# A change to a kernel

A Trainium2 kernel in raw Bass for eight cores. Each change is traced through the code before it is run; then its result is given, and at the end why.

## The inputs

From the reference program:

~~~python
D_MODEL = 1024
BATCH = 1
SEQ = 1024
DEPTH = 1
DEC_BATCH = 1
DEC_SEQ = 512
PAST_LEN = 128
GRID_W = 64
HEAD_DIM = 64
ATTN_HEADS = 8
ATTN_KV_HEADS = 2
ATTN_GROUP = ATTN_HEADS // ATTN_KV_HEADS
ATTN_WIDTH = ATTN_HEADS * HEAD_DIM
KV_WIDTH = ATTN_KV_HEADS * HEAD_DIM
Q_BLOCK = 128
ROPE_THETA = 10000.0
RWKV_HEADS = 8
RWKV_HEAD = 64
RWKV_WIDTH = RWKV_HEADS * RWKV_HEAD
DECAY_LORA = 64
AAA_LORA = 64
GATE_LORA = 128
N_DIR = 2
LNX_EPS = 64e-5
N_BRANCH = 2
D_FF = ((-(-8 * D_MODEL // 3) + 255) // 256) * 256
NORM_EPS = 1e-6
OFF_Q = 0
OFF_K = OFF_Q + ATTN_WIDTH
OFF_V = OFF_K + KV_WIDTH
OFF_R = OFF_V + KV_WIDTH
OFF_RK = OFF_R + RWKV_WIDTH
OFF_RV = OFF_RK + RWKV_WIDTH
OFF_WD = OFF_RV + RWKV_WIDTH
OFF_AD = OFF_WD + N_DIR * DECAY_LORA
OFF_GD = OFF_AD + N_DIR * AAA_LORA
OFF_GATE = OFF_GD + GATE_LORA
IN_COLS = OFF_GATE + N_BRANCH * D_MODEL
SHIFT_COLS = OFF_GATE - OFF_R
kernel_name = "hybrid_axial_gqa_rwkv7_bidir_encoder"
_drawn_inputs = setup_inputs
def setup_inputs(seed: int = 0) -> dict:
    key = jax.random.key(seed)
    ks = jax.random.split(key, 32)
    nrm = lambda k, shape, s: jax.random.normal(k, shape, jnp.float32) * s
    gain = lambda k, shape: 1.0 + 0.05 * jax.random.normal(k, shape, jnp.float32)
    L = DEPTH
    return {
        "x_prompt": nrm(ks[0], (BATCH, SEQ, D_MODEL), 1.0),
        "x_sample": nrm(ks[1], (DEC_BATCH, DEC_SEQ, D_MODEL), 1.0),
        "ln_mix_pre": gain(ks[2], (L, D_MODEL)),
        "ln_mix_post": gain(ks[3], (L, D_MODEL)),
        "ln_ffn_pre": gain(ks[4], (L, D_MODEL)),
        "ln_ffn_post": gain(ks[5], (L, D_MODEL)),
        "w_in": nrm(ks[6], (L, D_MODEL, IN_COLS), D_MODEL ** -0.5),
        "q_gain": gain(ks[7], (L, HEAD_DIM)),
        "k_gain": gain(ks[8], (L, HEAD_DIM)),
        "shift_mu": jax.random.uniform(ks[9], (L, SHIFT_COLS), jnp.float32),
        "w0": jax.random.uniform(ks[10], (L, N_DIR, RWKV_WIDTH), jnp.float32, -6.0, 0.0),
        "w_up": nrm(ks[11], (L, N_DIR, DECAY_LORA, RWKV_WIDTH), 0.5 * DECAY_LORA ** -0.5),
        "a0": nrm(ks[12], (L, N_DIR, RWKV_WIDTH), 0.2),
        "a_up": nrm(ks[13], (L, N_DIR, AAA_LORA, RWKV_WIDTH), 0.2 * AAA_LORA ** -0.5),
        "g_up": nrm(ks[14], (L, GATE_LORA, RWKV_WIDTH), GATE_LORA ** -0.5),
        "k_k": 0.85 + nrm(ks[15], (L, RWKV_WIDTH), 0.05),
        "k_a": gain(ks[16], (L, RWKV_WIDTH)),
        "r_k": nrm(ks[17], (L, RWKV_HEADS, RWKV_HEAD), 0.1),
        "lnx_w": gain(ks[18], (L, RWKV_WIDTH)),
        "lnx_b": nrm(ks[19], (L, RWKV_WIDTH), 0.01),
        "w_branch": nrm(ks[20], (L, N_BRANCH, ATTN_WIDTH, D_MODEL), ATTN_WIDTH ** -0.5),
        "w_out": nrm(ks[21], (L, D_MODEL, D_MODEL), D_MODEL ** -0.5),
        "w_ffn_in": nrm(ks[22], (L, D_MODEL, 2 * D_FF), D_MODEL ** -0.5),
        "w_ffn_out": nrm(ks[23], (L, D_FF, D_MODEL), D_FF ** -0.5),
    }
def setup_inputs(seed=0):
    import zlib
    import numpy as np
    out = dict(_drawn_inputs(seed))
    spreads = {}
    factors = {'q_gain': 8.0, 'k_gain': 8.0, 'w_up': 2.75, 'lnx_b': 26.205, 'k_k': 3.248, 'lnx_w': 3.169}
    for name, (base, spread) in spreads.items():
        noise = np.random.default_rng([zlib.crc32(name.encode()), seed]).standard_normal(out[name].shape)
        drawn = base * np.exp(spread * noise) if base else spread * noise
        out[name] = __import__('jax').numpy.asarray(drawn.astype(out[name].dtype))
    for name, factor in factors.items():
        out[name] = (out[name] * factor).astype(out[name].dtype)
    return out
~~~

## The kernel

This version passes the check below. Parts that the changes do not touch are left out, as marked.

~~~python
from contextlib import ExitStack
import numpy as np
import concourse.bass as bass
from concourse import mybir
F32 = mybir.dt.float32
F32R = mybir.dt.float32r
ALU = mybir.AluOpType
ACT = mybir.ActivationFunctionType
AX = mybir.AxisListType
P = 128
CORES = 8
D = 1024
KD = D // P
N_PROMPT, N_SAMPLE = 1024, 512
TB = 256
NB = N_PROMPT // TB
NPRE = NB - 1
PRE = NPRE * TB
N = PRE + TB
HALO = TB + 2
CB = TB // P
SLOTS_PRE = PRE // P
NCH = N // P
HD = 64
# ... lines 25 to 27 left out
WIDTH = HEADS * HD
KW = WIDTH // P
PAIRS = KW
D_FF = 2816
KF = D_FF // P
# ... lines 33 to 45 left out
class Arena:
    def __init__(self, nc, ctx, tag):
        self.nc, self.ctx, self.tag = nc, ctx, tag
    def sb(self, name, shape, dt=F32):
        return self.ctx.enter_context(self.nc.sbuf_tensor(f"{self.tag}_{name}", list(shape), dt))
    def ps(self, name, shape=(P, 512), dt=F32):
        return self.ctx.enter_context(self.nc.psum_tensor(f"{self.tag}_{name}", list(shape), dt))
def product(pe, out, w, x, kt, start=True, stop=True):
# ... lines 54 to 60 left out
        self.sem, self.at, self.ends, n = sem, {}, [], 0
# ... lines 62 to 95 left out
        self.ln = [a.sb(name, [P, KD]) for name in self.NORMS]
# ... lines 97 to 109 left out
def preparation(a, sem, kind, const, scaled, at, uT, wd_s, ad_s, gd_s, lora_ready, stored, bonus_s=None, gt_s=None, lent=None):
# ... lines 111 to 113 left out
    W = 2 * TB if OWN else PRE
    par_s, rkh_s, ka1_s, sel_s, hs_s, id_s, ones_s = (
# ... lines 116 to 122 left out
    if OWN:
        sq_s, er_s = lent["sq"], a.sb("er", [P, W])
    else:
        sq_s = kd_s
# ... lines 127 to 179 left out
        done = lambda ins, name: act_prep.done(ins, u, name)
# ... lines 181 to 191 left out
                act.wait_ge(dve_prep.sem, dve_prep.value(u - 1, "before"))
# ... lines 193 to 253 left out
        done = lambda ins, name: dve_prep.done(ins, u, name)
# ... lines 255 to 312 left out
            done(dve.tensor_tensor(sig_s[:, 0:w], cum_s[:, 0:w], sig_s[:, 0:w], ALU.subtract), "before")
# ... lines 314 to 342 left out
    def pe_piece(pe, u, piece):
        done = lambda ins, name: pe_prep.done(ins, u, name)
# ... lines 345 to 383 left out
        if piece == 10 and OWN:
            pe.wait_ge(dve_prep.sem, dve_prep.value(u, "rb"))
            act_did("g")
            done(pe.matmul(PR[:, 2 * TB:3 * TB], hs_s[:, :], sq_s[:, 0:TB], start=True, stop=True), "sumrb")
    def finished(eng):
# ... lines 389 to 395 stand in the diff
        sem = lambda name: ctx.enter_context(nc.semaphore("pr_" + name))
        QK, QUARTERS = 2, KD // 2
        BANKS = 6
        h_hi, h_lo = (a.sb(n, [P, KD, NB, HALO], F32R) for n in ("h_hi", "h_lo"))
        rms = a.sb("rms", [P, NB, HALO])
        ln_s = const.ln[0]
        mu_s, mu1, muh = (a.sb(n, [P, NB_IN]) for n in ("mu", "mu1", "muh"))
        eps_s = a.sb("eps", [P, 1])
        w_s = [a.sb(f"w{i}", [P, KD * P]) for i in range(2)]
        w_hi = [a.sb(f"whi{i}", [P, KD, P], F32R) for i in range(2)]
        w_lo = [a.sb(f"wlo{i}", [P, KD, P], F32R) for i in range(2)]
# ... lines 407 to 409 left out
        RING = 3
        sq_s = z_s[:, :, :, :].rearrange("p i g n -> p (i g n)")[:, 0:RING * QK * HALO].rearrange(
            "p (r k n) -> p r k n", r=RING, k=QK)
        u_ps = [a.ps(f"u_ps{i}") for i in range(BANKS)]
        ones_in, const_in, par_ready = sem("ones_in"), sem("const_in"), sem("par_ready")
        par_in, x_in = sem("par_in"), [sem(f"x_in{i}") for i in range(QUARTERS)]
        squares, sums, stds, rstds = sem("squares"), sem("sums"), sem("stds"), sem("rstds")
        h_hi_ready, h_lo_ready, mu_ready = sem("h_hi_ready"), sem("h_lo_ready"), sem("mu_ready")
        w_loaded = [sem(f"w_loaded{i}") for i in range(2)]
        w_hi_ready, w_lo_ready = sem("w_hi_ready"), sem("w_lo_ready")
# ... lines 420 to 425 stand in the diff
        products_to = lambda b: at_product[b, NB - 1] + 1
        split_view = lambda tile: tile[:, :].rearrange("p (k n) -> p k n", k=KD)
        z_of = lambda b: {B_WD: wd_s, B_AD: ad_s, B_K: k_att}.get(b)
        STORED = [b for b in range(NB_IN) if z_of(b) is None]
        def z_tile(b):
            tile = z_s[:, b % 2, :, :] if z_of(b) is None else z_of(b).rearrange("p (g n) -> p g n", g=NB)
            return tile[:, first(b):NB, :]
        def wait_stored(eng, b):
            eng.wait_ge(z_stored[b % 2], 16 * sum(i % 2 == b % 2 for i in STORED if i <= b))
        def wait_lora(pe):
            pe.wait_ge(const_in, const.LOADED)
            pe.wait_ge(tanh_done, 1)
            pe.wait_ge(mixed, B_AD + 1)
        pre = preparation(Arena(nc, ctx, "pp"), lambda name: ctx.enter_context(nc.semaphore("pp_" + name)), "pre",
                          const, scaled, at, uT, wd_s, ad_s, None, wait_lora, wait_stored)
        x_s = pre.work[:, 0:KD * HALO].rearrange("p (i k n) -> p i k n", i=QUARTERS, k=QK)
# ... lines 442 to 455 left out
        with nc.Block() as block:
            @block.sync
            def _(sp):
                def load(b):
                    if b >= 2:
                        sp.wait_ge(w_lo_ready, b - 1)
                    sp.dma_start(w_s[b % 2][:, :], at["w_in"][b]).then_inc(w_loaded[b % 2], 16)
                def begin(b, g):
# ... lines 464 to 469 stand in the diff
                        if b in B_Q:
                            place = uT[B_Q[0]][:, B_Q.index(b) * TB:(B_Q.index(b) + 1) * TB]
                        sp.dma_start(place, z_tile(b)).then_inc(z_stored[b % 2], 16)
                sp.dma_start(const.ones[:, :], at["ones"]).then_inc(ones_in, 16)
                for tile, src in ((ln_s, at["ln_mix_pre"]), (mu_s, at["mu"])):
                    sp.dma_start(tile[:, :], src).then_inc(par_in, 16)
                for g in range(NB):
                    for i in range(QUARTERS):
                        if g:
                            sp.wait_ge(h_lo_ready, KD * (g - 1) + QK * (i + 1))
                            sp.wait_ge(squares, QUARTERS * (g - 1) + i + 1)
                        sp.dma_start(x_s[:, i, :, :], at["xT"][g][:, i * QK:(i + 1) * QK, :]).then_inc(x_in[i], 16)
                    if g == 0:
                        load(0)
                        const.load(sp, at, const_in)
                        pre.sync_start(sp)
                load(1)
# ... lines 487 to 492 stand in the diff
                    if g == NB - 1:
                        u = u_s[b % 2][:, first(b):NB, :]
                        pool.wait_ge(u_scaled, products_to(b))
                        if b:
                            pool.wait_ge(mixed, b)
                        pool.tensor_tensor(t_s[:, first(b):NB, :], u[:, :, 0:TB], u[:, :, 2:HALO], ALU.add).then_inc(neighbours, 1)
                for g in range(NB):
                    for i in range(QUARTERS):
                        n = g * QUARTERS + i
                        pool.wait_ge(x_in[i], 16 * (g + 1))
                        if n >= RING:
                            pool.wait_ge(sums, n - RING + 1)
                        pool.tensor_tensor(sq_s[:, n % RING, :, :], x_s[:, i, :, :], x_s[:, i, :, :], ALU.mult).then_inc(squares, 1)
                walk(nothing, end, lambda u, i: pre.pool(pool, u, i))
            @block.scalar
            def _(act):
                def split(b):
# ... lines 510 to 512 left out
                    act.activation(w_hi[b % 2][:, :, :], split_view(w_s[b % 2]), ACT.Copy).then_inc(w_hi_ready, 1)
# ... lines 514 to 516 left out
                def end(b, g):
# ... lines 518 to 524 left out
                    if b == B_WD:
                        act.wait_ge(mixed, b + 1)
                        act.activation(wd_s, wd_s, ACT.Tanh).then_inc(tanh_done, 1)
                act.wait_ge(mu_ready, 1)
                for g in range(NB):
                    for i in range(QUARTERS):
                        act.wait_ge(x_in[i], 16 * (g + 1))
                        for k in range(i * QK, (i + 1) * QK):
                            act.activation(h_hi[:, k, g, :], x_s[:, i, k % QK, :], ACT.Copy, scale=ln_s[:, k:k + 1])\
                                .then_inc(h_hi_ready, 1)
                        if g == 0 and i == QUARTERS - 1:
                            split(0)
                    act.wait_ge(sums, QUARTERS * (g + 1))
                    act.activation(rms[:, g, :], pre.PR[:, g % 2 * 512:g % 2 * 512 + HALO], ACT.Sqrt, scale=1.0 / D,
                                   bias=eps_s[:, :]).then_inc(stds, 1)
                walk(begin, end, lambda u, i: pre.act(act, u, i))
            @block.vector
            def _(dve):
                def split(b):
                    dve.wait_ge(w_hi_ready, b + 1)
                    if b >= 2:
                        dve.wait_ge(product_done, products_to(b - 2))
                    dve.tensor_tensor(w_lo[b % 2][:, :, :], split_view(w_s[b % 2]), w_hi[b % 2][:, :, :].bitcast(F32),
                                      ALU.subtract).then_inc(w_lo_ready, 1)
# ... lines 549 to 588 left out
            def _(pe):
                def sum_squares(g):
                    for n in range(g * QUARTERS, (g + 1) * QUARTERS):
                        pe.wait_ge(squares, n + 1)
                        if g >= 2:
                            pe.wait_ge(stds, g - 1)
                        for k in range(QK):
                            mm = pe.matmul(pre.PR[:, g % 2 * 512:g % 2 * 512 + HALO], const.ones[:, :], sq_s[:, n % RING, k, :],
                                           start=n % QUARTERS == 0 and k == 0, stop=n % QUARTERS == QUARTERS - 1 and k == QK - 1)
                        mm.then_inc(sums, 1)
# ... lines 599 to 612 left out
def attend_and_prepare(nc, const, first_tiles, banks, begin, scaled, br_s, gt_s, wd_s, ad_s, k_att, uT, at):
    ctx = ExitStack()
    with ctx:
        a = Arena(nc, ctx, "at")
        sem = lambda name: ctx.enter_context(nc.semaphore("at_" + name))
# ... lines 618 to 632 left out
        after = 3 * TB + P
# ... lines 634 to 638 left out
        bank = lambda tile, i: tile[:, i * TG:(i + 1) * TG]
# ... lines 640 to 644 left out
        own = preparation(Arena(nc, ctx, "po"), lambda name: ctx.enter_context(nc.semaphore("po_" + name)), "own",
# ... lines 646 to 649 left out
        eps_set, squares, sums, roots, spread, norms, turned, normed = (
# ... lines 651 to 689 left out
        with nc.Block() as block:
# ... lines 691 to 717 left out
            def _(act):
                act.wait_ge(eps_set, 1)
                def attend(what, u, *i):
# ... lines 721 to 739 left out
                    if what == "shift":
                        kt = i[0]
# ... lines 742 to 817 left out
            def _(pe):
                def attend(what, u, *i):
# ... lines 820 to 873 left out
                    if what == "shift":
                        kt = i[0]
# ... lines 876 to 900 left out
NBLK = P // BLOCK
SOLVED = 2 * 4 * NBLK
AHEAD = 4
# ... lines 904 to 926 left out
def recurrence(nc, ctx, const, y_s, S_own, ring, scaled, first, banks, blocks_a, blocks_z, fetch_end, at):
    sem = lambda name: ctx.enter_context(nc.semaphore("rw_" + name))
# ... lines 929 to 946 left out
    SL, SZ = AHEAD + 3, 4
# ... lines 948 to 966 left out
    tables_in, masks_in, zeroed, entered, fetched = (
        sem(m) for m in ("tables_in", "masks_in", "zeroed", "entered", "fetched"))
# ... lines 969 to 983 left out
    both = [f"{i}{d}" for i in R2 for d in D2]
# ... lines 985 to 1007 left out
        for _, r, n in Begin.LATER:
# ... lines 1009 to 1032 left out
    def place(m, d, rr, h):
        at = ((2 * d + rr) * 2 + h) * NBLK
# ... lines 1035 to 1110 left out
        done = lambda ins, name: dve_solve.done(ins, m, name)
# ... lines 1112 to 1135 left out
    def front_products(pe, r, n):
        done = lambda ins, name: pe_front.done(ins, r, name)
        def bank_free(m):
            if r >= AHEAD and r % 2 == 0:
                pe.wait_ge(act_turn.sem, act_turn.value(r - AHEAD + 1, ("X", "bk")[m]))
# ... lines 1141 to 1168 left out
    def run():
        with ExitStack() as stage:
# ... lines 1171 to 1175 left out
            Z, X = ([a.sb(f"{m}{s}", [P, 2, 2 * P]) for s in range(SZ)] for m in "ZX")
            T = [[a.sb(f"T{i}{d}", [P, 2 * P]) for d in D2] for i in R2]
# ... lines 1178 to 1182 left out
            with nc.Block() as block:
                @block.sync
                def _(sp):
                    for d in D2:
                        sp.dma_start(level_s[:, d, :, :], at["levels"][d].rearrange("l p n -> p l n")).then_inc(tables_in, 16)
                    def scan(r, n):
                        if r == FETCH_AT and n == 0:
# ... lines 1190 to 1196 stand in the diff
                        if what == "X":
                            pool.wait_ge(z_in, 4 * 16 * (r // 2 + 1))
                            if r >= SZ:
                                pool.wait_ge(pe_scan.sem, pe_scan.value(r - SZ, "u_1"))
                            pool_turn.done(pool.tensor_tensor(
                                Z[r % SZ][:, :, :].rearrange("p d (h b i) -> p (d h) b i", h=2, i=BLOCK),
                                Zc_s[r % 2][:, :, :].unsqueeze(2).broadcast_to([P, 4, NBLK, BLOCK]),
                                same_s[:, :].rearrange("p (b i) -> p b i", i=BLOCK).unsqueeze(1)
# ... lines 1205 to 1207 left out
                def _(act):
                    def turn(r, what):
# ... lines 1210 to 1215 left out
                        if what == "X":
                            if r >= SZ:
                                act.wait_ge(dve_level.sem, dve_level.whole((r - SZ) // 2 + 1))
                            act.wait_ge(pe_turn.sem, pe_turn.value(r, "X"))
# ... lines 1220 to 1228 left out
                    def scan(r, n):
                        for d in D2:
# ... lines 1231 to 1236 left out
                            if n == 4 and goes_on(r):
                                p, s = pair_of(r, d), step_of(r)
                                act.wait_ge(pe_scan.sem, pe_scan.value(r, f"ys_{d}"))
                                for h in range(2):
                                    q = half(h)
                                    scale = scaled.between[q, p, d:d + 1] if own(r) else scaled.keep[q, p, s:s + 1]
# ... lines 1243 to 1303 left out
                def _(pe):
# ... lines 1305 to 1322 left out
                    def level(m, n, part):
                        done = lambda ins, name: pe_level.done(ins, m, name)
                        for i in R2:
                            r = 2 * m + i
                            for d in D2:
# ... lines 1328 to 1334 left out
                                        pe.wait_ge(act_turn.sem, act_turn.value(r, "X"))
# ... lines 1336 to 1350 left out
                                if part == "end":
                                    pe.wait_ge(dve_level.sem, dve_level.value(m, f"T{n}_{i}{d}"))
# ... lines 1353 to 1409 left out
FETCHED = 4
def spare_parts(spare):
    x, sq = (spare[:, i * KD * TB:(i + 1) * KD * TB].rearrange("p (k n) -> p k n", k=KD) for i in range(2))
    at = 2 * KD * TB
# ... lines 1414 to 1422 stand in the diff
    ctx = ExitStack()
    with ctx:
        a = Arena(nc, ctx, "fi")
        sem = lambda name: ctx.enter_context(nc.semaphore("fi_" + name))
        RING = FETCHED
        FFN_KT = (8, 8, KF - 16)
        J_BRANCH, J_OUT, J_FFN, J_LAST = 2 * KD, 3 * KD, 4 * KD, 4 * KD + 2 * KF
        JOBS = J_LAST + 3 * KD
        T = TB
        def kind_of(j):
            if j < J_BRANCH:
                return "gate", j // 2, j % 2, KD
            if j < J_OUT:
                return "branch", j - J_BRANCH, 0, KD
            if j < J_FFN:
                return "out", j - J_OUT, 0, KD
            if j < J_LAST:
                return "ffn_in", (j - J_FFN) // 2, (j - J_FFN) % 2, KD
            return "ffn_out", (j - J_LAST) // 3, (j - J_LAST) % 3, FFN_KT[(j - J_LAST) % 3]
        x_s, sq_s, w_s, (std, rstd, *s_s) = spare_parts(spare)
        m_s = a.sb("m", [P, KD, T])
        ln_s = const.ln
        ones_s, eps_s = const.ones, a.sb("eps", [P, 1])
        h_hi, h_lo = (a.sb(m, [P, KD, T], F32R) for m in ("h_hi", "h_lo"))
# ... lines 1447 to 1449 left out
        w_hi = [a.sb(f"whi{i}", [P, KD, P], F32R) for i in range(RING)]
        w_lo = [a.sb(f"wlo{i}", [P, KD, P], F32R) for i in range(RING)]
# ... lines 1452 to 1454 left out
        ysq_s = m_s[:, 0:CB * WIDTH // T, :].rearrange("p k n -> p (k n)")
        mean, var = a.sb("mean", [P, H2]), a.sb("var", [P, H2])
        par_s, id_s, lnx_eps = const.par, const.id, a.sb("lnx_eps", [P, 1])
        banks = [a.ps(f"b{i}") for i in range(6)]
        SUM = a.ps("sum")[:, 0:T]
        TURN = a.ps("turn")[:, 0:T]
# ... lines 1461 to 1523 stand in the diff
                    kt = kind_of(j)[3]
                    if j >= RING:
                        act.wait_ge(w_loaded[j % RING], 16 * (j // RING))
                        act.wait_ge(product_done, j - RING + 1)
                    act.activation(w_hi[j % RING][:, 0:kt, :], view(w_s[j % RING], kt), ACT.Copy).then_inc(w_hi_ready, 1)
                def root(n):
                    act.wait_ge(sums, n + 1)
                    act.activation(std[:, :], SUM, ACT.Sqrt, scale=1.0 / D, bias=eps_s[:, :]).then_inc(stds, 1)
                def high_parts(ln):
                    for k in range(KD):
                        act.activation(h_hi[:, k, :], x_s[:, k, :], ACT.Copy, scale=ln[:, k:k + 1]).then_inc(h_hi_ready, 1)
                act.wait_ge(eps_set, 1)
                split_high(0)
# ... lines 1537 to 1552 stand in the diff
                    if kind == "gate":
                        act.wait_ge(scaled_gate, j + 1)
                        act.activation(ga_s[:, i, k, :], ga_s[:, i, k, :], ACT.Sigmoid).then_inc(gate_ready, 1)
                    if kind == "branch":
                        act.wait_ge(merged, k + 1)
                        act.activation(g_hi[:, k, :], p_s[k % 2][:, :], ACT.Copy).then_inc(g_hi_ready, 1)
                    if kind == "ffn_in" and i == 0:
                        act.wait_ge(inner_scaled, 2 * k + 1)
                        act.activation(s_s[k % 2][:, :], s_s[k % 2][:, :], ACT.Silu).then_inc(silu_ready, 1)
                    if kind == "ffn_in" and i == 1:
                        act.wait_ge(inner, k + 1)
# ... lines 1564 to 1581 stand in the diff
                dve.memset(eps_s[:, :], EPS).then_inc(eps_set, 1)
                y = y_s[:, :, :].rearrange("p c (h n) -> p (c h) n", n=HD)
                over = lambda s: s[:, :].unsqueeze(2).broadcast_to([P, H2, HD])
                def centre_y():
                    dve.tensor_reduce(mean[:, :], y, AX.X, ALU.add).then_inc(stat, 1)
                    dve.wait_ge(stat, 1)
# ... lines 1588 to 1597 stand in the diff
                    dve.tensor_tensor(y, y, over(var), ALU.mult).then_inc(stat, 1)
                def branch(b):
                    dve.wait_ge(turned, b + 1)
                    o = br_s[:, KW + b, :]
                    dve.scalar_tensor_tensor(out=o, in0=TURN, scalar=par_s[:, LN_W, b:b + 1],
                                             in1=o, op0=ALU.mult, op1=ALU.add).then_inc(mixed, 1)
                    dve.wait_ge(mixed, b + 1)
                    ins = dve.scalar_tensor_tensor(out=o, in0=o, scalar=par_s[:, LN_B, b:b + 1],
                                                   in1=gt_s[:, b, :], op0=ALU.add, op1=ALU.mult)
# ... lines 1607 to 1646 stand in the diff
                        dve.wait_ge(br_hi_ready, 1)
                        dve.tensor_tensor(br_lo[:, :, :], br_s[:, :, :], br_hi[:, :, :].bitcast(F32), ALU.subtract)\
                            .then_inc(br_lo_ready, 1)
                    if kind == "branch":
# ... lines 1651 to 1656 left out
                        ins.then_inc(gated, 1)
                        dve.wait_ge(gated, k + 1)
                        dve.tensor_tensor(p_s[k % 2][:, :], p_s[k % 2][:, :], q_s[k % 2][:, :], ALU.add).then_inc(merged, 1)
                        dve.wait_ge(g_hi_ready, k + 1)
                        dve.tensor_tensor(g_lo[:, k, :], p_s[k % 2][:, :], g_hi[:, k, :].bitcast(F32), ALU.subtract)\
# ... lines 1662 to 1668 stand in the diff
                            dve.wait_ge(inner, k - 1)
                        dve.tensor_tensor((s_s, q_s)[i][k % 2][:, :], inner_ps(k, i), rstd[:, :], ALU.mult).then_inc(inner_scaled, 1)
                    if kind == "ffn_in" and i == 1:
                        dve.wait_ge(silu_ready, k + 1)
                        dve.wait_ge(inner_scaled, 2 * k + 2)
                        dve.tensor_tensor(p_s[k % 2][:, :], s_s[k % 2][:, :], q_s[k % 2][:, :], ALU.mult).then_inc(inner, 1)
# ... lines 1675 to 1695 stand in the diff
                    def part(out, w0, n, xs, x0=0, **flags):
                        return product(pe, out, (lambda k: whi[:, w0 + k, :], lambda k: wlo[:, w0 + k, :]),
                                       tuple((lambda k, x=x: x[:, x0 + k, :]) for x in xs), n, **flags)
                    def part_as_ready(out, xs, ready, before=0):
                        for k in range(KD):
# ... lines 1701 to 1707 stand in the diff
                        if j == 0:
                            mm = part_as_ready(gate_ps(k, i), (h_hi, h_lo), h_lo_ready)
                        else:
                            mm = part(gate_ps(k, i), 0, KD, (h_hi, h_lo))
                    elif kind == "branch":
# ... lines 1713 to 1715 left out
                        if k >= 6:
                            pe.wait_ge(gated, k - 5)
# ... lines 1718 to 1727 stand in the diff
                            mm = part(out_ps(k), 0, KD, (g_hi, g_lo))
                    elif kind == "ffn_in":
                        if k >= 3:
                            pe.wait_ge(inner_scaled, 2 * (k - 3) + i + 1)
                        if j == J_FFN:
                            mm = part_as_ready(inner_ps(k, i), (h_hi, h_lo), h_lo_ready, KD)
                        else:
                            mm = part(inner_ps(k, i), 0, KD, (h_hi, h_lo))
                    else:
# ... lines 1737 to 1748 stand in the diff
                            pe.wait_ge(mixed, b)
                        else:
                            pe.wait_ge(stat, 6)
                        for c in range(CB):
# ... lines 1753 to 1763 stand in the diff
def columns(v):
    return np.ascontiguousarray(v.reshape(-1, P).T)
class Share:
    def __init__(self, core):
        self.prompt = core < NB
# ... lines 1769 to 1771 left out
        before = [(b, False) for b in range(self.block)]
        after = [(b, True) for b in range(n_blocks - 1, self.block, -1)]
# ... lines 1774 to 1862 left out
    for core in range(CORES):
# ... lines 1864 to 1875 left out
    return maps
def build(nc, shapes):
# ... lines 1878 to 1883 stand in the diff
    with nc.sbuf_tensor("branches", [P, 2 * KW, TB], F32) as br_s, nc.sbuf_tensor("rw_gate", [P, KW, TB], F32) as gt_s, \
            nc.sbuf_tensor("y", [P, CB, WIDTH], F32) as y_s, nc.sbuf_tensor("spare", [P, PAIRS * 3 * PRE], F32) as spare, \
            ExitStack() as always:
        const = Constants(Arena(nc, always, "co"))
        with ExitStack() as ctx:
            scaled = Scaled(Arena(nc, ctx, "sc"), spare)
            with nc.sbuf_tensor("states", [P, PAIRS, 2, P], F32) as states, nc.sbuf_tensor("ring", [P, 2, 4 * P], F32) as ring:
# ... lines 1891 to 1903 stand in the diff
def kernel(**inputs):
    import concourse.bacc as bacc
# ... lines 1906 to 1912 left out
~~~

## The check

Each version is built for the chip and then run in the instruction-level simulator with its race detector on. The run must end, and the outputs must be finite and agree with the reference within bounds. A version can fail by a data race, a semaphore race, a deadlock, NaN or inf, wrong values, a read of memory that it has not written, or a refusal by the build. The simulator fills memory that was never written with NaN and refuses most reads of bytes that still belong to an earlier tile.

## Change 1, to the kernel above

~~~diff
--- before.py
+++ after.py
@@ -389,7 +389,7 @@
         for s in (dve_prep, act_prep, pool_prep, pe_prep):
             eng.wait_ge(s.sem, s.whole(NU))
     return Preparation((sync_piece, pool_piece, act_piece, dve_piece, pe_piece), sync_start, finished, PR, work)
-def project(nc, const, uT, scaled, wd_s, ad_s, k_att, br_s, gt_s, at):
+def project(nc, const, uT, rstd_own, scaled, wd_s, ad_s, k_att, br_s, gt_s, at):
     ctx = ExitStack()
     with ctx:
         a = Arena(nc, ctx, "pr")
@@ -420,6 +420,7 @@
         product_done, u_scaled, neighbours, middles, mixed = (
             sem(m) for m in ("product_done", "u_scaled", "neighbours", "middles", "mixed"))
         tanh_done, z_stored = sem("tanh_done"), [sem(f"z_stored{i}") for i in range(2)]
+        rstd_stored = sem("rstd_stored")
         first = lambda b: NPRE if b in OWN_BLOCKS else 0
         PRODUCTS = [(b, g) for b in range(NB_IN) for g in range(first(b), NB)]
         at_product = {bg: i for i, bg in enumerate(PRODUCTS)}
@@ -464,6 +465,9 @@
                     if g == first(b) and b + 2 < NB_IN:
                         load(b + 2)
                 def end(b, g):
+                    if b == 0 and g == NB - 1:
+                        sp.wait_ge(rstds, NB)
+                        sp.dma_start(rstd_own, rms[:, NB - 1, 1:TB + 1]).then_inc(rstd_stored, 16)
                     if g == NB - 1 and z_of(b) is None:
                         sp.wait_ge(mixed, b + 1)
                         place = uT[b][:, first(b) * TB:N]
@@ -487,6 +491,7 @@
                 walk(begin, end, lambda u, i: pre.sync(sp, u, i))
                 for i in range(2):
                     wait_stored(sp, max(b for b in STORED if b % 2 == i))
+                sp.wait_ge(rstd_stored, 16)
             @block.gpsimd
             def _(pool):
                 def end(b, g):
@@ -1190,7 +1195,7 @@
                             sp.wait_ge(pe_scan.sem, pe_scan.whole(PP * SLOTS_PRE))
                             fetch_end(sp, fetched)
                     walk(lambda r, n: send_front(sp, r, n), lambda m, part: send_solution(sp, m, part), nothing, nothing, scan)
-                    sp.wait_ge(fetched, 16 * (1 + FETCHED))
+                    sp.wait_ge(fetched, 16 * (2 + FETCHED))
                 @block.gpsimd
                 def _(pool):
                     def turn(r, what):
@@ -1414,9 +1419,10 @@
     w = [spare[:, at + i * KD * P:at + (i + 1) * KD * P] for i in range(FETCHED)]
     at += FETCHED * KD * P
     return x, sq, w, [spare[:, at + i * TB:at + (i + 1) * TB] for i in range(4)]
-def fetch(sp, spare, at, fetched):
-    x, _, w, _ = spare_parts(spare)
+def fetch(sp, spare, at, rstd_own, fetched):
+    x, _, w, (_, rstd, *_) = spare_parts(spare)
     sp.dma_start(x, at["xT_own"]).then_inc(fetched, 16)
+    sp.dma_start(rstd, rstd_own).then_inc(fetched, 16)
     for j, tile in enumerate(w):
         sp.dma_start(tile, at["w_rest"][j]).then_inc(fetched, 16)
 def finish(nc, yT, br_s, y_s, gt_s, spare, weights, const):
@@ -1461,63 +1467,43 @@
         gate_ps = lambda k, i: banks[(2 * k + i) % 6][:, 0:T]
         branch_ps = lambda k, b: banks[k % 6][:, b * T:(b + 1) * T]
         inner_ps = lambda k, i: banks[k % 3 * 2 + i][:, 0:T]
-        out_ps = lambda k: banks[2 + k % 3][:, 0:T]
+        out_ps = lambda k: banks[2 + k // 2][:, k % 2 * T:(k % 2 + 1) * T]
         eps_set = sem("eps_set")
-        squares, sums, stds, rstds = sem("squares"), sem("sums"), sem("stds"), sem("rstds")
+        squares, gathered, sums, stds, rstds = (sem(n) for n in ("squares", "gathered", "sums", "stds", "rstds"))
         h_hi_ready, h_lo_ready = sem("h_hi_ready"), sem("h_lo_ready")
         stat, y_squares, y_stds, turned, mixed, br_ready = (
             sem(n) for n in ("stat", "y_squares", "y_stds", "turned", "mixed", "br_ready"))
         br_hi_ready, br_lo_ready = sem("br_hi_ready"), sem("br_lo_ready")
         w_loaded = [sem(f"w_loaded{i}") for i in range(RING)]
         w_hi_ready, w_lo_ready, product_done = sem("w_hi_ready"), sem("w_lo_ready"), sem("product_done")
+        OUT, X2, FFN = range(3)
         scaled_gate, gate_ready, gated, merged, g_hi_ready, g_lo_ready = (
             sem(n) for n in ("scaled_gate", "gate_ready", "gated", "merged", "g_hi_ready", "g_lo_ready"))
-        out_copied, scaled, x2_early, x2_late = (sem(n) for n in ("out_copied", "scaled", "x2_early", "x2_late"))
+        scaled, added = sem("scaled"), sem("added")
         inner_scaled, silu_ready, inner, f_hi_ready, f_lo_ready = (
             sem(n) for n in ("inner_scaled", "silu_ready", "inner", "f_hi_ready", "f_lo_ready"))
         y_stored = sem("y_stored")
-        POOL_LOW = lambda j: j % 3 != 0
-        low_of = [sem("low_pool"), sem("low_dve")]
-        low_count = [[sum(POOL_LOW(i) == (e == 0) for i in range(j + 1)) for j in range(JOBS)] for e in range(2)]
-        def wait_low(eng, j):
-            e = 0 if POOL_LOW(j) else 1
-            eng.wait_ge(low_of[e], low_count[e][j])
         AHEAD = 3
         view = lambda tile, kt: tile[:, 0:kt * P].rearrange("p (k n) -> p k n", k=kt)
         QUARTERS = 4
         of = lambda q: slice(q * KD // QUARTERS, (q + 1) * KD // QUARTERS)
-        def add(eng, q, ready):
-            eng.tensor_tensor(x_s[:, of(q), :], x_s[:, of(q), :], m_s[:, of(q), :], ALU.add).then_inc(ready, 1)
-        def wait_x2(eng, n, q):
-            early = q < QUARTERS // 2
-            eng.wait_ge(x2_early if early else x2_late, n * QUARTERS // 2 + q % (QUARTERS // 2) + 1)
         with nc.Block() as block:
             @block.sync
             def _(sp):
                 for j in range(RING, JOBS):
                     kt = kind_of(j)[3]
-                    wait_low(sp, j - RING)
+                    sp.wait_ge(w_lo_ready, j - RING + 1)
                     sp.dma_start(w_s[j % RING][:, 0:kt * P], weights[j][:, 0:kt * P]).then_inc(w_loaded[j % RING], 16)
-                for q in (0, 2, 1, 3):
-                    wait_x2(sp, 1, q)
+                for q in range(QUARTERS):
+                    sp.wait_ge(added, KD + (q + 1) * KD // QUARTERS)
                     sp.dma_start(yT[:, of(q), :], x_s[:, of(q), :]).then_inc(y_stored, 16)
                 sp.wait_ge(y_stored, 16 * QUARTERS)
-            def split_low(eng, j):
-                kt = kind_of(j)[3]
-                eng.wait_ge(w_hi_ready, j + 1)
-                eng.tensor_tensor(w_lo[j % RING][:, 0:kt, :], view(w_s[j % RING], kt),
-                                  w_hi[j % RING][:, 0:kt, :].bitcast(F32), ALU.subtract)\
-                    .then_inc(low_of[0 if POOL_LOW(j) else 1], 1)
             @block.gpsimd
             def _(pool):
-                for j in range(JOBS):
-                    if POOL_LOW(j):
-                        split_low(pool, j)
-                    if j in (J_FFN - 1, JOBS - 1):
-                        n = 0 if j < J_FFN else 1
-                        for q in range(QUARTERS // 2):
-                            pool.wait_ge(scaled, QUARTERS * n + q + 1)
-                            add(pool, q, x2_early)
+                for n in range(2):
+                    for k in range(KD):
+                        pool.wait_ge(scaled, KD * n + k + 1)
+                        pool.tensor_tensor(x_s[:, k, :], x_s[:, k, :], m_s[:, k, :], ALU.add).then_inc(added, 1)
             @block.scalar
             def _(act):
                 def split_high(j):
@@ -1537,16 +1523,15 @@
                 high_parts(ln_s[0])
                 for j in range(1, AHEAD):
                     split_high(j)
-                act.activation(sq_s[:, :, :], x_s[:, :, :], ACT.Square).then_inc(squares, 1)
-                root(0)
                 act.wait_ge(stat, 3)
                 act.activation(ysq_s, y_s[:, :, :].rearrange("p c n -> p (c n)"), ACT.Square).then_inc(y_squares, 1)
-                act.wait_ge(stat, 4)
-                act.activation(var[:, :], var[:, :], ACT.Sqrt, scale=1.0 / HD, bias=lnx_eps[:, :]).then_inc(y_stds, 1)
                 for j in range(JOBS):
                     kind, k, i, _kt = kind_of(j)
                     if j + AHEAD < JOBS:
                         split_high(j + AHEAD)
+                    if j == 1:
+                        act.wait_ge(stat, 4)
+                        act.activation(var[:, :], var[:, :], ACT.Sqrt, scale=1.0 / HD, bias=lnx_eps[:, :]).then_inc(y_stds, 1)
                     if j == J_BRANCH - 3:
                         act.wait_ge(br_ready, 1)
                         act.activation(br_hi[:, :, :], br_s[:, :, :], ACT.Copy).then_inc(br_hi_ready, 1)
@@ -1564,18 +1549,16 @@
                         act.activation(f_hi[:, k, :], p_s[k % 2][:, :], ACT.Copy).then_inc(f_hi_ready, 1)
                     if kind == "out" or kind == "ffn_out" and i == 2:
                         act.wait_ge(product_done, j + 1)
-                        act.activation(m_s[:, k, :], out_ps(k), ACT.Copy, scale=ln_s[1 if kind == "out" else 3][:, k:k + 1])\
-                            .then_inc(out_copied, 1)
                         act.activation(sq_s[:, k, :], out_ps(k), ACT.Square).then_inc(squares, 1)
                     if j == J_FFN - 1:
-                        root(1)
+                        root(OUT)
                         for k in range(KD):
-                            wait_x2(act, 0, k * QUARTERS // KD)
+                            act.wait_ge(added, k + 1)
                             act.activation(h_hi[:, k, :], x_s[:, k, :], ACT.Copy, scale=ln_s[2][:, k:k + 1]).then_inc(h_hi_ready, 1)
                         act.activation(sq_s[:, :, :], x_s[:, :, :], ACT.Square).then_inc(squares, 1)
-                        root(2)
+                        root(X2)
                     if j == JOBS - 1:
-                        root(3)
+                        root(FFN)
             @block.vector
             def _(dve):
                 dve.memset(lnx_eps[:, :], LNX_EPS)
@@ -1588,10 +1571,11 @@
                     dve.tensor_scalar(mean[:, :], mean[:, :], 1.0 / HD, None, ALU.mult).then_inc(stat, 1)
                     dve.wait_ge(stat, 2)
                     dve.tensor_tensor(y, y, over(mean), ALU.subtract).then_inc(stat, 1)
-                def norm_y():
+                def vary_y():
                     dve.wait_ge(y_squares, 1)
                     dve.tensor_reduce(var[:, :], ysq_s.rearrange("p (h n) -> p h n", n=HD), AX.X, ALU.add)\
                         .then_inc(stat, 1)
+                def norm_y():
                     dve.wait_ge(y_stds, 1)
                     dve.reciprocal(var[:, :], var[:, :]).then_inc(stat, 1)
                     dve.wait_ge(stat, 5)
@@ -1607,40 +1591,45 @@
                     if b == KW - 1:
                         ins.then_inc(br_ready, 1)
                 def low(j):
-                    if j < JOBS and not POOL_LOW(j):
-                        split_low(dve, j)
+                    if j < JOBS:
+                        kt = kind_of(j)[3]
+                        dve.wait_ge(w_hi_ready, j + 1)
+                        dve.tensor_tensor(w_lo[j % RING][:, 0:kt, :], view(w_s[j % RING], kt),
+                                          w_hi[j % RING][:, 0:kt, :].bitcast(F32), ALU.subtract).then_inc(w_lo_ready, 1)
                 def invert(n):
                     dve.wait_ge(stds, n + 1)
                     dve.reciprocal(rstd[:, :], std[:, :]).then_inc(rstds, 1)
                     dve.wait_ge(rstds, n + 1)
-                def low_parts(n, ln):
-                    for k in range(KD):
-                        dve.wait_ge(h_hi_ready, KD * n + k + 1)
-                        dve.scalar_tensor_tensor(out=h_lo[:, k, :], in0=x_s[:, k, :], scalar=ln[:, k:k + 1],
-                                                 in1=h_hi[:, k, :].bitcast(F32), op0=ALU.mult, op1=ALU.subtract)\
-                            .then_inc(h_lo_ready, 1)
-                def add_normed(n):
-                    invert(2 * n + 1)
-                    dve.wait_ge(out_copied, KD * (n + 1))
-                    for q in range(QUARTERS):
-                        dve.tensor_tensor(m_s[:, of(q), :], m_s[:, of(q), :],
-                                          rstd[:, :].unsqueeze(1).broadcast_to([P, KD // QUARTERS, T]), ALU.mult).then_inc(scaled, 1)
-                    for q in range(QUARTERS // 2, QUARTERS):
-                        dve.wait_ge(scaled, QUARTERS * n + q + 1)
-                        add(dve, q, x2_late)
+                def low_part(n, ln, k):
+                    dve.wait_ge(h_hi_ready, KD * n + k + 1)
+                    dve.scalar_tensor_tensor(out=h_lo[:, k, :], in0=x_s[:, k, :], scalar=ln[:, k:k + 1],
+                                             in1=h_hi[:, k, :].bitcast(F32), op0=ALU.mult, op1=ALU.subtract)\
+                        .then_inc(h_lo_ready, 1)
+                def gather(n, k):
+                    dve.wait_ge(squares, n * (KD + 1) + k + 1)
+                    if k:
+                        if k > 1:
+                            dve.wait_ge(gathered, n * KD + k - 1)
+                        dve.tensor_tensor(sq_s[:, 0, :], sq_s[:, 0, :], sq_s[:, k, :], ALU.add).then_inc(gathered, 1)
+                def scale(n, k):
+                    dve.scalar_tensor_tensor(out=m_s[:, k, :], in0=out_ps(k), scalar=ln_s[2 * n + 1][:, k:k + 1], in1=rstd[:, :],
+                                             op0=ALU.mult, op1=ALU.mult).then_inc(scaled, 1)
                 low(0)
-                low_parts(0, ln_s[0])
-                for j in range(1, AHEAD):
-                    low(j)
+                for k in range(KD):
+                    low_part(0, ln_s[0], k)
+                low(1)
                 centre_y()
-                invert(0)
-                norm_y()
+                low(2)
                 for j in range(JOBS):
                     kind, k, i, _kt = kind_of(j)
                     low(j + AHEAD)
                     if kind == "gate":
                         dve.wait_ge(product_done, j + 1)
                         dve.tensor_tensor(ga_s[:, i, k, :], gate_ps(k, i), rstd[:, :], ALU.mult).then_inc(scaled_gate, 1)
+                    if j == 0:
+                        vary_y()
+                    if j == 1:
+                        norm_y()
                     if kind == "gate" and 4 <= j < 4 + KW:
                         branch(j - 4)
                     if j == J_BRANCH - 3:
@@ -1662,7 +1651,7 @@
                             .then_inc(g_lo_ready, 1)
                     if kind == "ffn_in":
                         if j == J_FFN:
-                            invert(2)
+                            invert(X2)
                         dve.wait_ge(product_done, j + 1)
                         if k >= 2:
                             dve.wait_ge(f_lo_ready, k - 1)
@@ -1675,21 +1664,32 @@
                         dve.wait_ge(f_hi_ready, k + 1)
                         dve.tensor_tensor(f_lo[:, k, :], p_s[k % 2][:, :], f_hi[:, k, :].bitcast(F32), ALU.subtract)\
                             .then_inc(f_lo_ready, 1)
+                    if kind == "out":
+                        gather(0, k)
+                    if kind == "ffn_out" and i == 2:
+                        gather(1, k)
                     if j == J_FFN - 1:
-                        add_normed(0)
-                        low_parts(1, ln_s[2])
+                        invert(OUT)
+                        LEAD = 4
+                        for k in range(KD + LEAD):
+                            if k < KD:
+                                scale(0, k)
+                            if k >= LEAD:
+                                low_part(1, ln_s[2], k - LEAD)
+                        dve.wait_ge(squares, KD + 1)
+                        dve.tensor_reduce(m_s[:, 0, :], sq_s[:, :, :].rearrange("p k n -> p n k"), AX.X, ALU.add)\
+                            .then_inc(gathered, 1)
                     if j == JOBS - 1:
-                        add_normed(1)
+                        invert(FFN)
+                        for k in range(KD):
+                            scale(1, k)
             @block.tensor
             def _(pe):
-                def sum_squares(n, per_block):
-                    done = (0, 1, KD + 1, KD + 2)[n]
+                def sum_squares(n):
+                    pe.wait_ge(gathered, (KD - 1, KD, 2 * KD - 1)[n])
                     if n:
                         pe.wait_ge(stds, n)
-                    for k in range(KD):
-                        pe.wait_ge(squares, done + (k + 1 if per_block else 1))
-                        mm = pe.matmul(SUM, ones_s[:, :], sq_s[:, k, :], start=k == 0, stop=k == KD - 1)
-                    mm.then_inc(sums, 1)
+                    pe.matmul(SUM, ones_s[:, :], (m_s if n == X2 else sq_s)[:, 0, :], start=True, stop=True).then_inc(sums, 1)
                 for j in range(JOBS):
                     kind, k, i, kt = kind_of(j)
                     whi, wlo = w_hi[j % RING], w_lo[j % RING]
@@ -1701,7 +1701,7 @@
                             pe.wait_ge(ready, before + k + 1)
                             mm = part(out, k, 1, xs, k, start=k == 0, stop=k == KD - 1)
                         return mm
-                    wait_low(pe, j)
+                    pe.wait_ge(w_lo_ready, j + 1)
                     if kind == "gate":
                         if j >= 6:
                             pe.wait_ge(scaled_gate, j - 5)
@@ -1718,10 +1718,7 @@
                         for b in range(2):
                             mm = part(branch_ps(k, b), b * KW, KW, (br_hi, br_lo), b * KW)
                     elif kind == "out":
-                        if k >= 3:
-                            pe.wait_ge(squares, 1 + k - 2)
-                        else:
-                            pe.wait_ge(gated, k + 3)
+                        pe.wait_ge(gated, k // 2 + 3)
                         if k == 0:
                             mm = part_as_ready(out_ps(k), (g_hi, g_lo), g_lo_ready)
                         else:
@@ -1737,12 +1734,8 @@
                         if k == 0:
                             pe.wait_ge(f_lo_ready, 8 * i + kt)
                             pe.wait_ge(inner_scaled, 2 * (KF - 1))
-                        if i == 0 and k >= 3:
-                            pe.wait_ge(squares, KD + 2 + k - 2)
                         mm = part(out_ps(k), 0, kt, (f_hi, f_lo), 8 * i, start=i == 0, stop=i == 2)
                     mm.then_inc(product_done, 1)
-                    if j == 0:
-                        sum_squares(0, False)
                     if 3 <= j < 3 + KW:
                         b = j - 3
                         if b:
@@ -1753,11 +1746,11 @@
                             mm = pe.transpose(TURN[:, c * P:(c + 1) * P], y_s[:, c, b * P:(b + 1) * P], id_s[:, :])
                         mm.then_inc(turned, 1)
                     if j == J_FFN - 1:
-                        sum_squares(1, True)
+                        sum_squares(OUT)
                     if j == J_FFN:
-                        sum_squares(2, False)
+                        sum_squares(X2)
                     if j == JOBS - 1:
-                        sum_squares(3, True)
+                        sum_squares(FFN)
 def blocks(w):
     k, c = w.shape
     return np.ascontiguousarray(w.reshape(k // P, P, c // P, P).transpose(2, 1, 0, 3)).reshape(c // P, P, k)
@@ -1878,6 +1871,7 @@
     at = {n: nc.dram_tensor(n, shape, F32, kind="ExternalInput").ap() for n, shape in shapes.items()}
     yT = nc.dram_tensor("yT", (P, KD, TB), F32, kind="ExternalOutput").ap()
     uT = nc.dram_tensor("uT", [NB_IN, P, N], F32, kind="Internal").ap()
+    rstd_own = nc.dram_tensor("rstd_own", [P, TB], F32, kind="Internal").ap()
     rounds = PAIRS // 2 * SLOTS_PRE + PAIRS * CB
     blocks_a = nc.dram_tensor("blocks_a", [rounds, NBLK * (BLOCK * 4 * P + BLOCK)], F32, kind="Internal").ap()
     blocks_z = nc.dram_tensor("blocks_z", [rounds // 2, 2, 2, 2, NBLK, BLOCK * BLOCK], F32, kind="Internal").ap()
@@ -1891,13 +1885,13 @@
                 ad_s = states[:, :, :, :].rearrange("p a d n -> p (a d n)")
                 wd_s = y_s[:, :, :].rearrange("p c n -> p (c n)")
                 k_att = ring[:, :, :].rearrange("p d n -> p (d n)")
-                project(nc, const, uT, scaled, wd_s, ad_s, k_att, br_s, gt_s, at)
+                project(nc, const, uT, rstd_own, scaled, wd_s, ad_s, k_att, br_s, gt_s, at)
                 with ExitStack() as own:
                     scaled.add_own(Arena(nc, own, "so"))
                     first = First(Arena(nc, own, "rf"))
                     banks = own.enter_context(nc.psum_tensor("rw_FR", [P, 8 * P], F32))
                     begin, go_on = recurrence(nc, own, const, y_s, states, ring, scaled, first, banks, blocks_a, blocks_z,
-                                              lambda sp, fetched: fetch(sp, spare, at, fetched), at)
+                                              lambda sp, fetched: fetch(sp, spare, at, rstd_own, fetched), at)
                     attend_and_prepare(nc, const, first, banks, begin, scaled, br_s, gt_s, wd_s, ad_s, k_att, uT, at)
                     go_on()
         finish(nc, yT, br_s, y_s, gt_s, spare, at["w_rest"], const)
~~~

### Trace

1. Hunks in order.
- `project` takes `rstd_own`, adds semaphore `rstd_stored`, and has SP store `rms[:, NB - 1, 1:TB + 1]` to DRAM.
- The final `fetched` wait goes from 16·5 to 16·6, and `fetch` loads `rstd` into `spare`.
- In `finish`, `out_ps` becomes two outputs per bank in banks 2 to 5, and `gathered` and `added` are new. The low/x2 helper semaphores go, and all weight low parts move to DVE under `w_lo_ready`.
- Pool only adds `m_s` into `x_s`. ACT loses its copy out of PSUM and its first root. DVE gains `gather`, `scale` and a reduce.
- PE sums one tile per norm and loses its `squares` waits. `build` adds the DRAM tensor.

2. Is `rms` complete and still alive when stored? SP executes `sp.wait_ge(rstds, NB)` at b = 0, g = 3. The squares, sums and stds feeding `rstds` need only the x loads issued before `walk`, so SP blocks nothing it depends on. Columns 1 to 256 are the centre of a 258-wide halo, matching the neighbour taps 0:TB and 2:HALO. The line that increments `rstds` is left out. `sp.wait_ge(rstd_stored, 16)` closes lifetime, and the DRAM write before its later read.

3. Where does `rstd` land? `spare` has 4·3·768 = 9216 floats. x and sq take 4096, w takes 4096, and four tiles of 256 end at 9216, so `rstd` is 8448 to 8704. The fetch follows `pe_scan.whole(PP * SLOTS_PRE)`, the same gate as the neighbouring w tiles. Readers of that region inside the recurrence are left out. Six DMAs make 96 = 16·(2+4), so the count agrees.

4. Start-up cycle? DVE runs low(0), the eight low parts, low(1), centre_y (stat 1 to 3), low(2). ACT runs split_high(0), high_parts, splits 1 and 2, then waits stat 3, which centre_y meets without needing split 3. At j = 0 DVE scales the gate and `vary_y` raises stat to 4. At j = 1 ACT waits stat 4 after split 4 (product_done 1), then `norm_y` takes stat to 6. PE wants stat 6 after j = 3. No cycle.

5. Weight ring. At job j SP waits `w_lo_ready` ≥ j−3, and ACT waits `product_done` ≥ j−3 before overwriting `w_hi`. DVE's low follows `w_hi_ready` j+1, so overwriting `w_lo` is ordered through ACT. low(j+3) at DVE trip j needs only product_done j. The ring holds at j = 4, at a middle job and at the last.

6. Counts. `squares`: 8 for out, 1 for x2, 8 for ffn_out. `gather(1,k)` waits 9+k+1, which agrees. `gathered`: 7, then 8 from the reduce, then 15. PE waits (7, 8, 15). gather(0,7) waits 6, and gather(1,2) waits 9 after gather(1,1) made 9. Roots 0 to 2 match `stds` 1 to 3.

7. Reuse of `sq_s` and `m_s`. ACT's square of all `x_s` follows root(OUT), hence the PE read of tile 0. The reduce overwrites `m_s[:,0,:]` after `squares` 9, which follows `added` 8, so Pool has read it. ACT's first ffn_out square follows root(X2), which follows the reduce. scale(1,0) follows stds 3, hence PE's X2 read. These accesses are ordered.

8. Pool adds. `scaled` reaches 8, then 16, and `added` matches. With LEAD 4, DVE reaches low_part(0) after scale(4). It needs h_hi_ready 9, from `added` 1, from `scaled` 1. No cycle. Stores wait 8+2(q+1), giving 10, 12, 14 and 16.

9. Operands of `scale`: in0 in PSUM, the scalar pointer and in1 in SBUF, so one PSUM tensor input, which is legal. The reduce over "p n k" is strided but in SBUF.

10. PSUM reuse across phases. Out k lies in bank 2+k//2, last used by branch k' = 2+k//2, and `gated` ≥ k//2+3 covers it. At ffn_in k = 1 PE overwrites bank 2. It has passed h_lo_ready 16 at J_FFN, and low_part(7) is behind `scaled` 8, so the `scale` reads are done. At ffn_out, inner_scaled 42 covers all inner products but the last, in banks 0 and 1.

11. Does the second half's `start=True` damage the first? The Trainium skill's PSUM page says the start clears written-bits over the whole 2 KiB bank but not data. Out 0 is finished before out 1 starts, and ffn_out finishes its three parts per k in turn. Values survive.

12. Who else touches a bank while PE fills its other half? Out 0 is `banks[2][:, 0:256]`, out 1 is `banks[2][:, 256:512]`. ACT does `act.wait_ge(product_done, j + 1)` and then squares `out_ps(0)`. Meanwhile PE proceeds to out 1 with `pe.wait_ge(gated, k // 2 + 3)`, i.e. 3, met before, and `w_lo_ready` for job J_OUT+1, which DVE issues three trips ahead. Neither follows ACT's square of out 0.

13. Did an earlier line order this? The removed `pe.wait_ge(squares, ...)` lines guarded reuse of three banks, with each output in its own bank, so adjacent outputs never met. Now k = 1, 3, 5 and 7 share a bank with the output ACT is reading, and no `squares` wait remains on PE before the end. ffn_out repeats it: part i = 0 of k = 1 writes bank 2 while ACT squares k = 0.

14. Are disjoint columns enough? The Trainium skill's PSUM page says a TensorE write and a ScalarE read of one bank and quadrant collide even at disjoint columns, and asks for ordering by bank. All 128 partitions are used by both. The printed gate and inner layouts keep one product per bank. A checker that compares only bytes would see no overlap here.

15. Forecast: addresses, counts, lifetimes and cycles close. The remaining fault is the unordered PE write and ACT read in one PSUM bank, first at out 1 against the square of out 0. If banks are compared, a bank conflict is reported there. If only bytes are compared, the values agree and the version passes. The stated bank rule makes the conflict the likelier first failure.

Verdict before the run: it fails with a data race (chance of passing: 45 in 100).

### Result

The version failed with a data race.

~~~text
PsumBankConflict: PSUM bank conflict (core 0): Activation READ(fi_b2) and the earlier PE WRITE(fi_b2) both use PSUM bank 2, partitions 0-31, and nothing orders them: the earlier instruction is PE instruction #3658 and engine Activation is only synchronized with PE instructions through #3640.
Prior Instruction I-10309 :  PE Matmult out=[dt.float32@fi_b2_set+256:[[512, 128], [1, 256]]] in=[dt.float32r@fi_g_lo_set+1280:[[2048, 128], [1, 256]], dt.float32r@fi_whi1_set+640:[[1024, 128], [1, 128]]] start_tensor_calc=False stop_tensor_calc=False tile_size=(128, 128) tile_position=(0, 0) 
Current Instruction I-8548 : ACT Activation wait:S[fi_product_done]>=25 out=[dt.float32@spare_set+2048:[[9216, 128], [1, 256]]] in=[dt.float32@fi_b2_set:[[512, 128], [1, 256]], 0, 1, 0] func=ActivationFunctionType.Square  update:S[fi_squares]++1
~~~

## Trying a fix

Steps 12 to 14: `fi_product_done` 25 belongs to out 0's Square; the `fi_b2_set+256` write is out 1. One repair is to order square before second half, in `ffn_out` too. Placing outputs k and k+4 together keeps eight outputs resident, with four outputs between dependent ones.

~~~diff
--- before.py
+++ after.py
@@ -1468,5 +1468,5 @@
         branch_ps = lambda k, b: banks[k % 6][:, b * T:(b + 1) * T]
         inner_ps = lambda k, i: banks[k % 3 * 2 + i][:, 0:T]
-        out_ps = lambda k: banks[2 + k // 2][:, k % 2 * T:(k % 2 + 1) * T]
+        out_ps = lambda k: banks[2 + k % 4][:, k // 4 * T:(k // 4 + 1) * T]
         eps_set = sem("eps_set")
         squares, gathered, sums, stds, rstds = (sem(n) for n in ("squares", "gathered", "sums", "stds", "rstds"))
@@ -1719,5 +1719,7 @@
                             mm = part(branch_ps(k, b), b * KW, KW, (br_hi, br_lo), b * KW)
                     elif kind == "out":
-                        pe.wait_ge(gated, k // 2 + 3)
+                        pe.wait_ge(gated, k % 4 + 3)
+                        if k >= 4:
+                            pe.wait_ge(squares, k - 3)
                         if k == 0:
                             mm = part_as_ready(out_ps(k), (g_hi, g_lo), g_lo_ready)
@@ -1735,4 +1737,6 @@
                             pe.wait_ge(f_lo_ready, 8 * i + kt)
                             pe.wait_ge(inner_scaled, 2 * (KF - 1))
+                        if i == 0 and k >= 4:
+                            pe.wait_ge(squares, KD + 1 + k - 3)
                         mm = part(out_ps(k), 0, kt, (f_hi, f_lo), 8 * i, start=i == 0, stop=i == 2)
                     mm.then_inc(product_done, 1)
~~~

Output k+4 now waits for the square of output k: counts 1 to 4 for `out`, 10 to 13 for `ffn_out`, after nine earlier squares. `gated` 3 to 6 matches branches 2 to 5 in those banks. ACT needs only an earlier product for each square, so no cycle arises. `scale` reads follow all squares and products. The remaining risk is a later fault in the new norm path, which the first run never reached. Chance of passing: 87 in 100.

The patched version passed the check.

The run confirms that the bank conflict is gone and that values agree; it was not run on a chip. The patch cures the fault and puts a `squares` wait back on PE at k ≥ 4. The `gated` wait there adds no order. "Four outputs between" should be three. "ACT needs only an earlier product" omits `w_loaded`, behind `w_lo_ready`. Of the norm path, "never reached" is too wide: `vary_y` and `norm_y` precede output 0's Square. No run tested the ffn_out hunk alone.

## Why change 1 failed

The rule: two engines may not use one PSUM bank and 32-partition quadrant unordered, even at disjoint columns. The Trainium skill's PSUM page states it. In the original kernel `banks[2 + k % 3]` with the removed `squares` waits kept PE off a bank still to be read.

A run on the chip would be harmed where the accesses overlap in time: the page reports `PSUM_COLLISION` for such a pair, with mostly wrong data for the reader.

The trace in hindsight. Step 12 decided it, and step 13 gives the reason. A false clause, harmless, stands in step 2: "need only the x loads". `sum_squares` also reads `const.ones`, ACT first waits `mu_ready`, and its `split(0)` reads `w_s`; the loads of ones, of the parameters and `load(0)` are likewise issued before `walk`. Step 5's "needs only `product_done` j" is too narrow as well, and harmless: `low(j + 3)` waits for ACT's `split_high(j + 3)`, which from j = 1 also waits for `w_loaded`, and ACT reaches it only after its earlier trips.

The result settles the doubt in steps 14 and 15: the checker compares banks, not bytes alone. The repeat in ffn_out (step 13) was not reported; the patched version removes it by the same layout and a `squares` wait from k = 4. Steps 2 and 3 rested partly on left-out lines, the increment of `rstds` and the readers of `spare`.

To carry over. When a change packs two matmul outputs into one PSUM bank, check that PE's write of either half is ordered against every other engine's access to the other half, by bank and quadrant rather than by column. When a removed wait guarded bank reuse, recheck which outputs are now neighbours in a bank.
